# A change to a kernel

A Trainium2 kernel in Tile. Each change is traced through the code before it is run; then its result is given, and at the end why.

## The inputs

From the reference program:

~~~python
D_MODEL = 1024
BATCH = 1
SEQ = 256
DEPTH = 2
N_MIXERS = 2
N_CONV_LAYERS = (DEPTH + 1) // 2
N_ATTN_LAYERS = DEPTH // 2
N_HEADS = 16
HEAD_DIM = D_MODEL // N_HEADS
MOBA_BLOCK = 256
MOBA_TOP_K = 3
Q_CHUNK = 64
CONV_WIDTH = 31
D_FF = 4 * D_MODEL
N_MOD = 6
EPS = 1e-6
kernel_name = "hybrid_conv_moba_adaln_trunk"
_drawn_inputs = setup_inputs
def setup_inputs(seed: int = 0) -> dict:
    key = jax.random.key(seed)
    ks = iter(jax.random.split(key, 32))
    nrm = lambda shape, s: jax.random.normal(next(ks), shape, jnp.float32) * s
    D = D_MODEL
    return {
        "x": nrm((BATCH, SEQ, D), 1.0),
        "c": nrm((BATCH, D), 1.0),
        "ada_w": nrm((DEPTH, D, N_MOD * D), 0.5 * D ** -0.5),
        "ada_b": nrm((DEPTH, N_MOD * D), 0.02),
        "mix_norm_g": 1.0 + nrm((DEPTH, D), 0.1),
        "mlp_norm_g": 1.0 + nrm((DEPTH, D), 0.1),
        "conv_w_in": nrm((N_CONV_LAYERS, D, 2 * D), D ** -0.5),
        "conv_b_in": nrm((N_CONV_LAYERS, 2 * D), 0.02),
        "conv_dw": nrm((N_CONV_LAYERS, CONV_WIDTH, D), CONV_WIDTH ** -0.5),
        "conv_dw_b": nrm((N_CONV_LAYERS, D), 0.02),
        "conv_ln_g": 1.0 + nrm((N_CONV_LAYERS, D), 0.1),
        "conv_ln_b": nrm((N_CONV_LAYERS, D), 0.02),
        "conv_w_out": nrm((N_CONV_LAYERS, D, D), D ** -0.5),
        "conv_b_out": nrm((N_CONV_LAYERS, D), 0.02),
        "attn_w_qkv": nrm((N_ATTN_LAYERS, D, 3 * D), D ** -0.5),
        "attn_q_norm_g": 1.0 + nrm((N_ATTN_LAYERS, HEAD_DIM), 0.1),
        "attn_k_norm_g": 1.0 + nrm((N_ATTN_LAYERS, HEAD_DIM), 0.1),
        "attn_w_o": nrm((N_ATTN_LAYERS, D, D), D ** -0.5),
        "mlp_w1": nrm((DEPTH, D, D_FF), D ** -0.5),
        "mlp_w2": nrm((DEPTH, D_FF, D), D_FF ** -0.5),
    }
def setup_inputs(seed=0):
    import zlib
    import numpy as np
    out = dict(_drawn_inputs(seed))
    spreads = {}
    factors = {'conv_b_in': 8.0,
     'conv_dw_b': 7.632,
     'conv_ln_b': 8.0,
     'conv_b_out': 8.0,
     'attn_q_norm_g': 8.0,
     'attn_k_norm_g': 6.435}
    for name, (base, spread) in spreads.items():
        noise = np.random.default_rng([zlib.crc32(name.encode()), seed]).standard_normal(out[name].shape)
        drawn = base * np.exp(spread * noise) if base else spread * noise
        out[name] = __import__('jax').numpy.asarray(drawn.astype(out[name].dtype))
    for name, factor in factors.items():
        out[name] = (out[name] * factor).astype(out[name].dtype)
    return out
~~~

## The kernel

This version passes the check below. Parts that the changes do not touch are left out, as marked.

~~~python
from contextlib import ExitStack
import concourse.bass as bass
import concourse.tile as tile
from concourse import mybir
from concourse.masks import make_identity
from concourse._compat import with_exitstack
F32 = mybir.dt.float32
F32R = mybir.dt.float32r
I32 = mybir.dt.int32
AF = mybir.ActivationFunctionType
OP = mybir.AluOpType
AX = mybir.AxisListType
P = 128
S = 256
D = 1024
KT = D // P
FF = 4096
H = 16
DH = 64
TAPS = 31
EPS = 1e-6
NE = S + 2
POOL_KT = 3
PE_CONV = (2, 3, 4, 5, 6, 7)
@with_exitstack
def trunk(ctx, tc, x, c, ada_w, ada_b, mix_g, mlp_g, w_in, b_in, dw, dw_b, ln_g, ln_b, w_out, b_out,
          w_qkv, qn_g, kn_g, w_o, w1, w2, out):
    nc = tc.nc
    sy, act, dve, pool, pe = nc.sync, nc.scalar, nc.vector, nc.gpsimd, nc.tensor
    const = ctx.enter_context(tc.tile_pool(name="const", bufs=1))
    wp = ctx.enter_context(tc.tile_pool(name="wp", bufs=3))
    work = ctx.enter_context(tc.tile_pool(name="work", bufs=3))
    small = ctx.enter_context(tc.tile_pool(name="small", bufs=4))
    mmp = ctx.enter_context(tc.tile_pool(name="mmp", bufs=4, space=bass.MemoryType.PSUM))
    axp = ctx.enter_context(tc.tile_pool(name="axp", bufs=3, space=bass.MemoryType.PSUM))
    dram = ctx.enter_context(tc.tile_pool(name="dram", bufs=2, space=bass.MemoryType.DRAM))
    def aux(name):
        return axp.tile([P, 512], F32, name=name, tag="ax")
    def aux1(name):
        return axp.tile([P, 512], F32, name=name, tag="a1", bufs=1)
    def mm_bank(name):
        return mmp.tile([P, 512], F32, name=name, tag="mm")
    cctx = ExitStack()
    cp = cctx.enter_context(tc.tile_pool(name="conv", bufs=1))
    sctx = ExitStack()
    sp = sctx.enter_context(tc.tile_pool(name="start", bufs=1))
    ident = const.tile([P, P], F32, name="ident")
    make_identity(nc, ident)
    VEC, cols = {}, {}
    def v128(ap):
        return ap.rearrange("l (n p) -> (l n) p", p=P)
    def stage(name, parts, eng):
        rows = sp.tile([P, P], F32, name=name + "r")
        at = 0
        for nm, ap, n in parts:
            if ap.shape[-1] == P:
                eng.dma_start(rows[at:at + n, :], ap)
            else:
                for h in range(2):
                    eng.dma_start(rows[at:at + 1, h * DH:(h + 1) * DH], ap)
            VEC[nm] = (name, at)
            at += n
        return rows[:at]
    def stage_t(name, rows):
        n = rows.shape[0]
        ps = aux1("vt")
        pe.transpose(ps[:, :n], rows, ident[:n, :n])
        cols[name] = const.tile([P, n], F32, name=name)
        dve.tensor_copy(cols[name], ps[:, :n])
    def V(name, i=0, n=1):
        t, at = VEC[name]
        return cols[t][:, at + i:at + i + n]
    rows_a = stage("va", [("c", v128(c), 8)], sy)
    warm = small.tile([P, 1], F32, name="warm")
    dve.memset(warm, 0.0)
    act.activation(warm, warm, AF.Sigmoid)
    rows_b = stage("vb", [("mix", v128(mix_g), 16), ("adab", v128(ada_b), 96)], act)
    cond = const.tile([P, KT, 32], F32, name="cond")
    dve.memset(cond, 0.0)
    stage_t("va", rows_a)
    csig = small.tile([P, KT], F32, name="csig")
# ... lines 82 to 92 stand in the diff
    sel = const.tile([P, 32], F32, name="sel")
    dve.tensor_add(sel, ident[:, 0:32], ident[:, 32:64])
    dve.tensor_add(sel, sel, ident[:, 64:96])
    dve.tensor_add(sel, sel, ident[:, 96:128])
    xT = const.tile([P, KT, S], F32, name="xT")
    xh = const.tile([P, KT, NE], F32R, name="xh")
    xl = const.tile([P, KT, NE], F32R, name="xl")
    pool.memset(xh[:, :, S:].bitcast(F32), 0.0)
    pool.memset(xl[:, :, S:].bitcast(F32), 0.0)
    rs_ext = const.tile([P, NE], F32, name="rs_ext")
    dve.memset(rs_ext, 1.0)
    mod = const.tile([P, 2, 6, KT], F32, name="mod")
    gm = const.tile([P, 2, 2, KT], F32, name="gm")
    def rsqrt(v, n):
        y = small.tile([P, 16], F32, name="rsq_y", tag="rsq_y")[:, :n]
        t = small.tile([P, 16], F32, name="rsq_t", tag="rsq_t")[:, :n]
        i = small.tile([P, 16], I32, name="rsq_i", tag="rsq_i")[:, :n]
        dve.tensor_scalar(i, v.bitcast(I32), 1, None, op0=OP.logical_shift_right)
        dve.tensor_scalar(y.bitcast(I32), i, -1.0, float(0x5F3759DF), op0=OP.mult, op1=OP.add)
        for _ in range(3):
            dve.tensor_mul(t, y, y)
            dve.scalar_tensor_tensor(t, t, -0.5, v, op0=OP.mult, op1=OP.mult)
            dve.scalar_tensor_tensor(y, t, 1.5, y, op0=OP.add, op1=OP.mult)
        return y
    def raw():
        return wp.tile([P, 2048], F32, name="raw", bufs=5)
    def load(src):
        r = raw()
        sy.dma_start(r, src)
        return r
    def split(r, pool_kt=POOL_KT):
        wh = wp.tile([P, 2048], F32R, name="wh")
        wl = wp.tile([P, 2048], F32R, name="wl")
        act.copy(wh, r)
        m = 256 * (8 - pool_kt)
        dve.tensor_sub(wl[:, :m], r[:, :m], wh[:, :m].bitcast(F32))
        if pool_kt:
            pool.tensor_tensor(wl[:, m:], r[:, m:], wh[:, m:].bitcast(F32), op=OP.subtract)
        return wh, wl
    def wview(w, a):
        return w.rearrange("p (a b) -> p a b", a=a)
    def kmajor(src):
        return src.rearrange("(k p) n -> p k n", p=P)
    def mm3(ps, wh, wl, ah, al, start, stop, **kw):
        pe.matmul(ps, wh, ah, start=start, stop=False, **kw)
        pe.matmul(ps, wh, al, start=False, stop=False, **kw)
        pe.matmul(ps, wl, ah, start=False, stop=stop, **kw)
    def ada_finish(l, v, i0, rs):
        n = rs.shape[1] // P
        ps = aux1("adac")
        for i in range(n):
            pe.matmul(ps[:, i:i + 1], rs[:, i * P:(i + 1) * P], ones1, start=True, stop=True)
        m = mod[:, l, v, i0:i0 + n]
        dve.tensor_add(m, ps[:, :n], V("adab", 48 * l + 8 * v + i0, n))
# ... lines 147 to 186 stand in the diff
        for i in range(0, KT, 2):
            ps = aux("xtp")
            for j in range(2):
                for t in range(2):
                    pe.transpose(ps[:, j * S + t * P:j * S + (t + 1) * P], xt[:, t, (i + j) * P:(i + j + 1) * P], ident)
            act.copy(xT[:, i:i + 2, :].rearrange("p a b -> p (a b)"), ps)
        ps = aux("r0b")
        for t in range(2):
            pe.transpose(ps[:, t * P:(t + 1) * P], r0[:, t:t + 1].to_broadcast([P, P]), ident)
# ... lines 196 to 209 stand in the diff
            pe.matmul(ps[:, 32 * i:32 * i + 32], Dr[:, i, :], ident[:32, :32], start=True, stop=True)
        dve.tensor_copy(dq.rearrange("p a b -> p (a b)"), ps[:, :256])
        ps = aux1("dwp")
        for i in range(KT):
# ... lines 214 to 239 stand in the diff
        for q in range(8):
            for g in range(4):
                pe.matmul(ps[32 * g:32 * g + 32, :S], W[:, g, q, :], G[:, g, 4 * q:4 * q + S],
                          start=(q == 0), stop=(q == 7), tile_position=(0, 32 * g))
        act.activation(vT[:, i, :], ps[:, :S], AF.Identity, bias=V("dw_b", i))
    def conv_dve(i):
        u, v = UT[i], vT[:, i, :]
        dve.tensor_scalar(v, u[:, 0:S], dwT[:, i, 0:1], V("dw_b", i), op0=OP.mult, op1=OP.add)
        for t in range(1, TAPS):
# ... lines 249 to 351 stand in the diff
    def norm_shift(l, v):
        sh = mod[:, l, v, :]
        act.copy(xh[:, :, S], sh)
        dve.tensor_sub(xl[:, :, S], sh, xh[:, :, S].bitcast(F32))
    def norm_scale(acc):
        ps = aux("nss")
        for t in range(2):
            pe.matmul(ps[:, t:t + 1], acc[:, t * P:(t + 1) * P], onesD[:, 0:1], start=True, stop=True)
        v = small.tile([P, 2], F32, name="nv")
        dve.tensor_scalar(v, ps[:, :2], EPS, None, op0=OP.add)
        r = rsqrt(v, 2)
        ps = aux("nrs")
        for t in range(2):
            pe.transpose(ps[:, t * P:(t + 1) * P], r[:, t:t + 1].to_broadcast([P, P]), ident)
        dve.tensor_copy(rs_ext[:, :S], ps[:, :S])
    def kouter(src, ah, al, gate, l, m, between=None):
        banks = [mm_bank("ko") for _ in range(4)]
# ... lines 369 to 380 stand in the diff
        norm_shift(l, 3)
        for n in range(KT):
            dve.scalar_tensor_tensor(xT[:, n, :], o8[n], gate[:, n:n + 1], xT[:, n, :], op0=OP.mult, op1=OP.add)
# ... lines 384 to 391 stand in the diff
        def fill():
            for f in slots.pop(0) if slots else ():
                f()
        with tc.tile_pool(name=f"mlp{l}", bufs=1) as mp:
            sh = mp.tile([P, FF // P, S], F32R, name="sh")
            sl = mp.tile([P, FF // P, S], F32R, name="sl")
            for b in range(FF // 256):
                wh, wl = split(load(kmajor(w1[l, :, b * 256:(b + 1) * 256])), 5 if l == 0 else 4)
                for j in range(2):
                    f = 2 * b + j
                    ps = mm_bank("m1")
                    for k in range(KT):
# ... lines 404 to 410 stand in the diff
                    act.activation(s, s, AF.Square)
                    dve.tensor_copy(sh[:, f, :], s)
                    dve.tensor_sub(sl[:, f, :], s, sh[:, f, :].bitcast(F32))
                fill()
            acc = work.tile([P, S], F32, name="acc", bufs=2)
            for b in range(D // 256):
                ps = mm_bank("m2")
                for kc in range(4):
                    wh, wl = split(load(kmajor(w2[l, kc * D:(kc + 1) * D, b * 256:(b + 1) * 256])), 5 if l == 0 else 4)
                    for j in range(2):
                        for k in range(KT):
                            o = 256 * k + P * j
                            kk = kc * KT + k
                            mm3(ps[:, j * S:(j + 1) * S], wh[:, o:o + P], wl[:, o:o + P], sh[:, kk, :], sl[:, kk, :],
                                start=(kk == 0 and j == 0), stop=(kk == FF // P - 1), skip_group_check=True)
                    fill()
                for j in range(2):
                    n = 2 * b + j
                    dve.scalar_tensor_tensor(xT[:, n, :], ps[:, j * S:(j + 1) * S], mod[:, l, 5, n:n + 1], xT[:, n, :],
                                             op0=OP.mult, op1=OP.add)
                    if l == 0:
                        norm_prep(1, 0, n, acc)
                if l == 1:
                    po = aux("ot")
                    for j in range(2):
# ... lines 436 to 442 stand in the diff
            if l == 0:
                norm_shift(1, 0)
                norm_scale(acc)
    seq = [(0, 5), (1, 1), (1, 0), (1, 2), (1, 4)]
    seq = [lambda l=l, v=v, q=q: ada_dve(l, v, q) for l, v in seq for q in range(4)]
    slots = [[] for _ in range(32)]
    for n, f in enumerate(seq):
        slots[n * 30 // len(seq)].append(f)
    mlp(0, slots)
    with tc.tile_pool(name="attn", bufs=1) as ap:
        dist = ap.tile([P, 384], F32, name="dist")
        pool.iota(dist[:, 0:128], pattern=[[1, 128]], base=0, channel_multiplier=-1, allow_small_or_imprecise_dtypes=True)
        pool.iota(dist[:, 128:384], pattern=[[1, 256]], base=-128, channel_multiplier=-1,
                  allow_small_or_imprecise_dtypes=True)
        for a, w, base in ((0, 128, 0), (128, 256, 128)):
            pool.affine_select(dist[:, a:a + w], dist[:, a:a + w], pattern=[[-1, w]], base=base, channel_multiplier=1,
                               compare_op=OP.is_ge, fill=-1e30)
        slopes = ap.tile([P, H], F32, name="slopes")
        for h in range(H):
            pool.memset(slopes[:, h:h + 1], 2.0 ** (-8.0 * (h + 1) / H))
        oh = ap.tile([P, KT, S], F32R, name="oh")
        ol = ap.tile([P, KT, S], F32R, name="ol")
        qt = (slice(0, 128), slice(128, 384))
        def heads4(b, tx):
            q = [ap.tile([P, S], F32, name="q", bufs=4) for _ in range(2)]
            k = [ap.tile([P, S], F32, name="k", bufs=4) for _ in range(2)]
            v = [ap.tile([P, S], F32, name="v", bufs=4) for _ in range(2)]
            st = aux("st")
            for z, dst in ((0, q), (1, k)):
                for j in range(2):
# ... lines 473 to 484 stand in the diff
            kb = aux("kb")
            for n in range(4):
                pe.transpose(kb[:, n * P:(n + 1) * P], rb[:, 2 * n:2 * n + 2, :].rearrange("p a b -> p (a b)"), ident)
            for j in range(2):
                dve.scalar_tensor_tensor(k[j], k[j], gqk, kb[:, j * S:(j + 1) * S], op0=OP.mult, op1=OP.mult)
            pvt = aux("pvt")
            for j in range(2):
                t = tx[2, j]
                dve.tensor_scalar(v[j], t[:, :S], t[:, S:S + 1], None, op0=OP.add)
                for tt in range(2):
                    pe.transpose(pvt[:, (2 * j + tt) * P:(2 * j + tt + 1) * P], v[j][:, tt * P:(tt + 1) * P], ident)
            vt = ap.tile([P, 4, P], F32, name="vt", bufs=2)
            act.copy(vt.rearrange("p a b -> p (a b)"), pvt)
            po = None
            for j in range(2):
                for h in range(2):
                    hs = slice(h * DH, (h + 1) * DH)
                    hd = 4 * b + 2 * j + h
                    bias = ap.tile([P, 384], F32, name="bias", bufs=3)
                    pool.tensor_tensor(bias, dist, slopes[:, hd:hd + 1].to_broadcast([P, 384]), op=OP.mult)
                    ss = aux("ss")
                    pe.matmul(ss[:, 0:128], q[j][hs, 0:128], k[j][hs, 0:128], start=True, stop=False,
                              skip_group_check=True)
                    pe.matmul(ss[:, 128:384], q[j][hs, 128:256], k[j][hs, 0:256], start=False, stop=True,
                              skip_group_check=True)
                    p = ap.tile([P, 384], F32, name="p", bufs=4)
                    mx = small.tile([P, 2], F32, name="mx")
                    sm = small.tile([P, 2], F32, name="sm")
                    for tt in range(2):
                        o = 4 * j + 2 * tt + h
                        dve.scalar_tensor_tensor(p[:, qt[tt]], ss[:, qt[tt]], r[:, o:o + 1], bias[:, qt[tt]],
                                                 op0=OP.mult, op1=OP.add)
                        dve.tensor_reduce(mx[:, tt:tt + 1], p[:, qt[tt]], axis=AX.X, op=OP.max, negate=True)
                        act.activation(p[:, qt[tt]], p[:, qt[tt]], AF.Exp, bias=mx[:, tt:tt + 1],
                                       accum_out=sm[:, tt:tt + 1])
                    dve.reciprocal(sm, sm)
                    for tt in range(2):
                        dve.tensor_scalar(p[:, qt[tt]], p[:, qt[tt]], sm[:, tt:tt + 1], None, op0=OP.mult)
                    pt = aux("pt")
                    for n in range(3):
                        pe.transpose(pt[:, n * P:(n + 1) * P], p[:, n * P:(n + 1) * P], ident)
                    pT = ap.tile([P, 384], F32, name="pT", bufs=3)
                    act.copy(pT, pt[:, :384])
                    if po is None:
                        po = aux1("po")
                    oc = po[hs, j * S:(j + 1) * S]
                    pe.matmul(oc, vt[:, 2 * j, hs], pT[:, 0:256], start=(j == 0), stop=False, skip_group_check=True)
                    pe.matmul(oc[:, 128:256], vt[:, 2 * j + 1, hs], pT[:, 256:384], start=False, stop=True,
                              skip_group_check=True)
                i = 2 * b + j
                act.copy(oh[:, i, :], po[:, j * S:(j + 1) * S])
                dve.tensor_sub(ol[:, i, :], po[:, j * S:(j + 1) * S], oh[:, i, :].bitcast(F32))
        for b in range(4):
            tx = {}
            for z in range(3):
                wh, wl = split(load(kmajor(w_qkv[0, :, z * D + b * 256:z * D + (b + 1) * 256])), 5)
                for j in range(2):
                    ps = mm_bank("qkv")
                    for k in range(KT):
                        o = 256 * k + P * j
                        mm3(ps[:, :NE], wh[:, o:o + P], wl[:, o:o + P], xh[:, k, :], xl[:, k, :],
                            start=(k == 0), stop=(k == KT - 1))
                    t = ap.tile([P, NE], F32, name="tqkv", bufs=8)
                    dve.tensor_mul(t, ps[:, :NE], rs_ext)
                    tx[z, j] = t
            heads4(b, tx)
            ada_dve(1, 3, b)
        kouter(w_o[0], oh, ol, mod[:, 1, 2, :], 1, 1)
    mlp(1, [[lambda q=q: ada_dve(1, 5, q)] for q in range(4)])
_INS = ["x", "c", "ada_w", "ada_b", "mix_norm_g", "mlp_norm_g", "conv_w_in", "conv_b_in", "conv_dw", "conv_dw_b",
        "conv_ln_g", "conv_ln_b", "conv_w_out", "conv_b_out", "attn_w_qkv", "attn_q_norm_g", "attn_k_norm_g",
        "attn_w_o", "mlp_w1", "mlp_w2"]
_OUTS = [((1, 256, 1024), "float32")]
def kernel(**inputs):
    import numpy as np
    import concourse.bacc as bacc
    from concourse.bass_utils import run_bass_kernel_spmd
    nc = bacc.Bacc("TRN2", target_bir_lowering=False, num_devices=1)
    arrays, args = {}, []
    for name in _INS:
        a = np.ascontiguousarray(inputs[name])
        arrays[f"in_{name}_dram"] = a
        args.append(nc.dram_tensor(f"in_{name}_dram", a.shape, mybir.dt.from_np(a.dtype), kind="ExternalInput").ap())
    for i, (shape, dtype) in enumerate(_OUTS):
        args.append(nc.dram_tensor(f"out_{i}_dram", shape, mybir.dt.from_np(np.dtype(dtype)), kind="ExternalOutput").ap())
# ... lines 570 to 573 left out
~~~

## The check

Each version is built for the chip and then run in the instruction-level simulator with its race detector on. The run must end, and the outputs must be finite and agree with the reference within bounds. A version can fail by a data race, a semaphore race, a deadlock, NaN or inf, wrong values, a read of memory that it has not written, or a refusal by the build. The simulator fills memory that was never written with NaN and refuses most reads of bytes that still belong to an earlier tile. Tile gives a tile its slot at its first write; tiles of one tag take their slots in the order in which the code first writes them, while other ready work may be reordered; a deadlock over slots is found when the kernel is built. The race detector takes semaphore waits and drains, with what follows from them, as order. Queue order serves between TensorE's matmuls and transposes, except in the row-tile case below; on another engine it does not order a compute instruction's write after an earlier compute instruction's read, whatever the distance. It also counts as data races, when nothing orders them, two engines on one PSUM bank and 32-partition quadrant, reads included; two matmuls from different row tiles of one tiling mode into one bank and quadrant; and two Pool instructions in which different Q7 cores both read or both write the same 16 partitions, the cores being counted from each operand's start partition. A wait on an engine's compute instruction covers its earlier compute instructions. Most reads of SBUF or PSUM bytes last written under another tensor's name are refused, padding included.

## Change 1, to the kernel above

~~~diff
--- before.py
+++ after.py
@@ -82,11 +82,15 @@
     act.activation(csig, V("c", 0, KT), AF.Sigmoid)
     dve.tensor_mul(cond[:, :, 0], V("c", 0, KT), csig)
     stage_t("vb", rows_b)
+    ones4 = const.tile([P, P], F32, name="ones4")
+    dve.memset(ones4, 1.0 / 512)
     ones1 = const.tile([P, 1], F32, name="ones1")
     dve.memset(ones1, 1.0)
     onesD = const.tile([P, P], F32, name="onesD")
     dve.memset(onesD, 1.0 / D)
-    hsel = const.tile([P, 2], F32, name="hsel")
+    sel4 = const.tile([P, 4], F32, name="sel4")
+    dve.tensor_copy(sel4, ident[:, 0:P:32])
+    hsel = const.tile([P, 32], F32, name="hsel")
     dve.memset(hsel, 0.0)
     for h in range(2):
         dve.memset(hsel[h * DH:(h + 1) * DH, h:h + 1], 1.0 / DH)
@@ -147,40 +151,80 @@
         if v in (1, 4):
             g = V("mix" if v == 1 else "mlp", 8 * l + i0, n)
             dve.scalar_tensor_tensor(gm[:, l, v // 4, i0:i0 + n], m, 1.0, g, op0=OP.add, op1=OP.mult)
-    def ada_load(l, v, q):
-        return load(kmajor(ada_w[l, :, v * D + q * 256:v * D + (q + 1) * 256]))
-    def ada_pe(l, parts, tiles=None):
+    def ada_store(l, v, i0, n, ps):
+        m = mod[:, l, v, i0:i0 + n]
+        b = V("adab", 48 * l + 8 * v + i0, n)
+        if len(ps.shape) == 3:
+            dve.tensor_add(m.rearrange("p (a b) -> p a b", a=ps.shape[1]), ps,
+                           b.rearrange("p (a b) -> p a b", a=ps.shape[1]))
+        else:
+            dve.tensor_add(m, ps, b)
+        if v in (1, 4):
+            g = V("mix" if v == 1 else "mlp", 8 * l + i0, n)
+            dve.scalar_tensor_tensor(gm[:, l, v // 4, i0:i0 + n], m, 1.0, g, op0=OP.add, op1=OP.mult)
+    def ada_q(l, v, q, r):
+        r = wview(r, KT)
         ps = aux("ada")
-        for n, (v, q) in enumerate(parts):
-            r = wview(tiles[n] if tiles else ada_load(l, v, q), KT)
-            for k in range(KT):
-                g = k % 4
-                pe.matmul(ps[32 * g:32 * g + 32, 256 * n:256 * n + 256], cond[:, k, :], r[:, k, :], start=(k < 4),
-                          stop=(k >= 4), tile_position=(0, 32 * g), skip_group_check=True)
-        rs = work.tile([P, 512], F32, name="ada_s", bufs=2)
-        act.copy(rs, ps)
-        for n, (v, q) in enumerate(parts):
-            ada_finish(l, v, 2 * q, rs[:, 256 * n:256 * n + 256])
-    dve_acc = {}
-    def ada_dve(l, v, q):
-        r = wview(ada_load(l, v, q), KT)
-        if q % 2 == 0:
-            dve_acc[l, v] = work.tile([P, 512], F32, name="ada_a", bufs=2)
-        a = dve_acc[l, v][:, 256 * (q % 2):256 * (q % 2) + 256]
-        dve.tensor_scalar(a, r[:, 0, :], cond[:, 0, 0:1], None, op0=OP.mult)
-        for k in range(1, KT):
-            dve.scalar_tensor_tensor(a, r[:, k, :], cond[:, k, 0:1], a, op0=OP.mult, op1=OP.add)
-        if q % 2 == 1:
-            ada_finish(l, v, 2 * (q - 1), dve_acc[l, v])
+        for k in range(KT):
+            g = k % 4
+            pe.matmul(ps[32 * g:32 * g + 32, 0:256], cond[:, k, :], r[:, k, :], start=(k < 4), stop=(k >= 4),
+                      tile_position=(0, 32 * g), skip_group_check=True)
+        rs = work.tile([P, 256], F32, name="ada_s", bufs=2)
+        act.copy(rs, ps[:, :256])
+        pc = aux1("adac")
+        for i in range(2):
+            pe.matmul(pc[:, i:i + 1], rs[:, i * P:(i + 1) * P], ones1, start=True, stop=True)
+        ada_store(l, v, 2 * q, 2, pc[:, :2])
+    def gemv4(ps, vec32, r, first, last):
+        for g in range(4):
+            pe.matmul(ps[32 * g:32 * g + 32, 0:256], vec32, r[:, 256 * g:256 * g + 256], start=first, stop=last,
+                      tile_position=(0, 32 * g), skip_group_check=True)
+    def gemv4_cols(ps):
+        rs = work.tile([P, 256], F32, name="ada_s", bufs=2)
+        act.copy(rs, ps[:, :256])
+        pc = aux1("adac")
+        for i in range(2):
+            pe.matmul(pc[:, 4 * i:4 * i + 4], rs[:, i * P:(i + 1) * P], sel4, start=True, stop=True)
+        return pc[:, :8].rearrange("p (i g) -> p g i", i=2)
+    ada_ps = {}
+    def ada_load(l, v, kp):
+        return load(kmajor(ada_w[l, 2 * kp * P:(2 * kp + 2) * P, v * D:(v + 1) * D]))
+    def ada_pe(l, v, kp):
+        r = ada_load(l, v, kp)
+        if kp == 0:
+            ada_ps[l, v] = aux("ada")
+        for j in range(2):
+            gemv4(ada_ps[l, v], cond[:, 2 * kp + j, :], r[:, 1024 * j:1024 * j + 1024],
+                  kp == 0 and j == 0, kp == 3 and j == 1)
+        if kp == 3:
+            ada_store(l, v, 0, KT, gemv4_cols(ada_ps[l, v]))
+    def ada_dve(l, v, kp):
+        r = ada_load(l, v, kp)
+        if kp == 0:
+            ada_ps[l, v] = work.tile([P, D], F32, name="ada_a", bufs=2)
+        for c0 in (0, 512):
+            a = ada_ps[l, v][:, c0:c0 + 512]
+            for j in range(2):
+                k = 2 * kp + j
+                w = r[:, 1024 * j + c0:1024 * j + c0 + 512]
+                if k == 0:
+                    dve.tensor_scalar(a, w, cond[:, k, 0:1], None, op0=OP.mult)
+                else:
+                    dve.scalar_tensor_tensor(a, w, cond[:, k, 0:1], a, op0=OP.mult, op1=OP.add)
+        if kp == 3:
+            pc = aux1("adac")
+            for i in range(KT):
+                pe.matmul(pc[:, i:i + 1], ada_ps[l, v][:, i * P:(i + 1) * P], ones1, start=True, stop=True)
+            ada_store(l, v, 0, KT, pc[:, :KT])
     xnT = cp.tile([P, KT, S], F32, name="xnT")
     dq = cp.tile([P, KT, 32], F32, name="dq")
     dwT = cp.tile([P, KT, TAPS], F32, name="dwT")
-    vT = cp.tile([P, KT, S], F32, name="vT")
+    vT = None
     def start_x(xt):
         ssq = small.tile([P, 2], F32, name="ssq0")
-        junk = sp.tile([P, D], F32, name="junk")
+        junk = xnT.rearrange("p k s -> p (k s)")
         for t in range(2):
-            act.activation(junk, xt[:, t], AF.Square, accum_out=ssq[:, t:t + 1])
+            act.activation(junk[:, t * D:(t + 1) * D], xt[:, t], AF.Square, accum_out=ssq[:, t:t + 1])
         v0 = small.tile([P, 2], F32, name="v0")
         dve.tensor_scalar(v0, ssq, 1.0 / D, EPS, op0=OP.mult, op1=OP.add)
         r0 = rsqrt(v0, 2)
@@ -196,14 +240,14 @@
         for i in range(KT):
             dve.tensor_mul(xnT[:, i, :], xT[:, i, :], ps[:, :S])
     def conv_consts():
-        Dr = sp.tile([32, KT, P], F32, name="Dr")
+        Dr = sp.tile([32, KT, P], F32, name="Dr", tag="dw")
         pool.memset(Dr, 0.0)
         for g in range(4):
             for j in range(4):
                 n = 8 if j < 3 else 7
                 src = dw[0, j:j + 4 * (n - 1) + 1:4, :].rearrange("q (i c) -> q i c", c=P)
                 act.dma_start(Dr[8 * g:8 * g + n, :, 32 * j:32 * j + 32], src[:, :, 32 * g:32 * g + 32])
-        dwr = sp.tile([TAPS, D], F32, name="dwr")
+        dwr = sp.tile([TAPS, D], F32, name="dwr", tag="dw")
         pool.dma_start(dwr, dw[0])
         ps = aux1("dqp")
         for i in range(KT):
@@ -214,26 +258,22 @@
             pe.transpose(ps[:, TAPS * i:TAPS * (i + 1)], dwr[:, i * P:(i + 1) * P], ident[:TAPS, :TAPS])
         dve.tensor_copy(dwT.rearrange("p a b -> p (a b)"), ps[:, :KT * TAPS])
     UT = {}
-    def conv_tile(i, psa, psg):
+    def glu(i, psa, psg, ba, bg):
         sg = cp.tile([P, S], F32, name="sg", bufs=3)
-        act.activation(sg, psg, AF.Sigmoid, bias=V("b_in", 8 + i))
-        if i in PE_CONV:
-            u = cp.tile([P, 288], F32, name="u", bufs=3)
-        else:
-            u = cp.tile([P, 288], F32, name=f"u{i}")
-        pool.memset(u[:, 0:TAPS - 1], 0.0)
-        dve.scalar_tensor_tensor(u[:, TAPS - 1:TAPS - 1 + S], psa, V("b_in", i), sg, op0=OP.add, op1=OP.mult)
-        if i not in PE_CONV:
-            UT[i] = u
-            return
+        act.activation(sg, psg, AF.Sigmoid, bias=bg)
+        UT[i] = cp.tile([P, 288], F32, name=f"u{i}")
+        pool.memset(UT[i][:, 0:TAPS - 1], 0.0)
+        dve.scalar_tensor_tensor(UT[i][:, TAPS - 1:TAPS - 1 + S], psa, ba, sg, op0=OP.add, op1=OP.mult)
+    def conv_pe(i):
+        u = UT[i]
         du = dram.tile([P, 288], F32, name="du")
         sy.dma_start(du[:, :286], u[:, :286])
-        G = cp.tile([P, 4, 284], F32, name="G", bufs=2)
+        G = vp.tile([P, 4, 284], F32, name="G", bufs=2)
         pool.memset(G[96:128, :, 283:284], 0.0)
         for j in range(4):
             w = 284 if j < 3 else 283
             sy.dma_start(G[32 * j:32 * j + 32, :, :w], du.rearrange("(g c) x -> c g x", g=4)[:, :, j:j + w])
-        W = cp.tile([P, 4, 8, 32], F32, name="W", bufs=2)
+        W = vp.tile([P, 4, 8, 32], F32, name="W", bufs=2)
         pool.tensor_tensor(W, dq[:, i].rearrange("p (g q) -> p g q", g=4)[:, :, :, None].to_broadcast([P, 4, 8, 32]),
                            sel[:, None, None, :].to_broadcast([P, 4, 8, 32]), op=OP.mult)
         ps = aux("cv")
@@ -249,103 +289,145 @@
             dve.scalar_tensor_tensor(v, u[:, t:t + S], dwT[:, i, t:t + 1], v, op0=OP.mult, op1=OP.add)
     banks = [mm_bank("ci") for _ in range(4)]
     half = [b[:, j * S:(j + 1) * S] for b in banks for j in range(2)]
-    xt = sp.tile([P, 2, D], F32, name="xt")
-    at0 = {0: [ada_load(0, 1, 0)]}
-    sy.dma_start(xt, x[0].rearrange("(t p) d -> p t d", p=P))
-    at0[0].append(ada_load(0, 0, 0))
-    start_x(xt)
-    def load_in(kp):
-        r = raw()
+    xt = sp.tile([P, 2, D], F32, name="xt", tag="xt")
+    def load_q(v, q):
+        return load(kmajor(ada_w[0, :, v * D + q * 256:v * D + (q + 1) * 256]))
+    def load_in(kp, hf):
+        r = sp.tile([P, 2048], F32, name="keep", bufs=4) if hf == 0 else raw()
         for j in range(2):
             sy.dma_start(r[:, 1024 * j:1024 * j + 1024].rearrange("p (a n) -> p a n", a=2),
-                         w_in[0, (2 * kp + j) * P:(2 * kp + j + 1) * P, :].rearrange("p (a n) -> p a n", a=2)[:, :, :512])
+                         w_in[0, (2 * kp + j) * P:(2 * kp + j + 1) * P, :].rearrange("p (a n) -> p a n", a=2)
+                         [:, :, 512 * hf:512 * hf + 512])
         return r
-    def mod_h(kp):
-        ada_pe(0, ((1, kp), (0, kp)), at0[kp])
-        for i in (2 * kp, 2 * kp + 1):
-            h = cp.tile([P, S], F32, name="h", bufs=3)
-            dve.tensor_scalar(h, xnT[:, i, :], gm[:, 0, 0, i:i + 1], mod[:, 0, 0, i:i + 1], op0=OP.mult, op1=OP.add)
-            act.copy(xh[:, i, :S], h)
-            dve.tensor_sub(xl[:, i, :S], h, xh[:, i, :S].bitcast(F32))
-    mod_h(0)
+    def put_h(i, shift):
+        h = sp.tile([P, S], F32, name="h", bufs=3)
+        dve.tensor_scalar(h, xnT[:, i, :], gm[:, 0, 0, i:i + 1], shift, op0=OP.mult, op1=OP.add)
+        act.copy(xh[:, i, :S], h)
+        dve.tensor_sub(xl[:, i, :S], h, xh[:, i, :S].bitcast(F32))
+    def in_mm(kp, wh, wl, outs):
+        for n in (0, 4, 1, 5, 2, 6, 3, 7):
+            for j in range(2):
+                i = 2 * kp + j
+                o = 1024 * j + n * P
+                mm3(outs[n], wh[:, o:o + P], wl[:, o:o + P], xh[:, i, :S], xl[:, i, :S],
+                    start=(i == 0 and n % 2 == 0), stop=(i == KT - 1), skip_group_check=True)
+    zero = const.tile([P, 1], F32, name="zero")
+    dve.memset(zero, 0.0)
+    keep, rq = [], []
+    rq.append(load_q(1, 0))
+    sy.dma_start(xt, x[0].rearrange("(t p) d -> p t d", p=P))
+    start_x(xt)
+    def scale_h(q):
+        ada_q(0, 1, q, rq[q])
+        for i in (2 * q, 2 * q + 1):
+            put_h(i, zero)
+    scale_h(0)
     for kp in range(4):
-        wh, wl = split(load_in(kp), 0 if kp < 2 else POOL_KT)
+        keep.append(load_in(kp, 0))
+        wh, wl = split(keep[kp], 0 if kp < 2 else POOL_KT)
         if kp < 3:
-            at0[kp + 1] = [ada_load(0, v, kp + 1) for v in (1, 0)]
-            mod_h(kp + 1)
-        for j in range(2):
-            i = 2 * kp + j
-            for n in range(8):
-                o = 1024 * j + n * P
-                mm3(half[n], wh[:, o:o + P], wl[:, o:o + P], xh[:, i, :S], xl[:, i, :S],
-                    start=(i == 0 and n % 2 == 0), stop=(i == KT - 1), skip_group_check=True)
+            rq.append(load_q(1, kp + 1))
+            scale_h(kp + 1)
+        in_mm(kp, wh, wl, half)
         if kp == 1:
             rows_c = stage("vc", [("b_in", v128(b_in), 16), ("dw_b", v128(dw_b), 8), ("ln_g", v128(ln_g), 8),
                                   ("ln_b", v128(ln_b), 8), ("b_out", v128(b_out), 8), ("mlp", v128(mlp_g), 16),
                                   ("qn", qn_g, 1), ("kn", kn_g, 1)], pool)
             stage_t("vc", rows_c)
             conv_consts()
-    sctx.close()
+    ev = sp.tile([P, 8, S], F32, name="ev", tag="xt")
+    for b in range(4):
+        (act.copy if b % 2 else dve.tensor_copy)(ev[:, 2 * b:2 * b + 2, :].rearrange("p a b -> p (a b)"), banks[b])
+    banks = [mm_bank("ci") for _ in range(4)]
+    half2 = [b[:, j * S:(j + 1) * S] for b in banks for j in range(2)]
+    shp = cp.tile([P, KT, 32], F32, name="shp")
+    pool.memset(shp, 0.0)
+    psb = aux1("shw")
+    rq = [load_q(0, 0)]
+    def shift_h(q):
+        ada_q(0, 0, q, rq[q])
+        for i in (2 * q, 2 * q + 1):
+            put_h(i, mod[:, 0, 0, i:i + 1])
+        dve.tensor_copy(shp[:, 2 * q:2 * q + 2, 0], mod[:, 0, 0, 2 * q:2 * q + 2])
+    shift_h(0)
+    for kp in range(4):
+        wh, wl = split(load_in(kp, 1))
+        if kp < 3:
+            rq.append(load_q(0, kp + 1))
+            shift_h(kp + 1)
+        in_mm(kp, wh, wl, half2)
+        for j in range(2):
+            gemv4(psb, shp[:, 2 * kp + j, :], keep[kp][:, 1024 * j:1024 * j + 1024],
+                  kp == 0 and j == 0, kp == 3 and j == 1)
     gqk = const.tile([P, 1], F32, name="gqk")
     dve.scalar_tensor_tensor(gqk, V("qn"), DH ** -0.5, V("kn"), op0=OP.mult, op1=OP.mult)
+    bias0 = const.tile([P, 2, 2, 2], F32, name="bias0")
+    pc = gemv4_cols(psb).rearrange("p (a g) i -> p a g i", a=2)
+    for a in range(2):
+        dve.tensor_add(bias0[:, a], pc[:, a], V("b_in", 8 * a, 4).rearrange("p (g i) -> p g i", g=2))
+    bias0 = bias0.rearrange("p a g i -> p a (g i)")
     for i in range(4):
-        conv_tile(i, half[i], half[4 + i])
-    for i in range(4, 8):
-        r = raw()
-        for a in range(2):
-            sy.dma_start(r.rearrange("p (k a n) -> p k a n", k=KT, a=2)[:, :, a, :],
-                         kmajor(w_in[0, :, a * D + i * P:a * D + (i + 1) * P]))
-        wh, wl = split(r)
-        ps = mm_bank("ci")
-        for k in range(KT):
-            for a in range(2):
-                o = 256 * k + P * a
-                mm3(ps[:, a * S:(a + 1) * S], wh[:, o:o + P], wl[:, o:o + P], xh[:, k, :S], xl[:, k, :S],
-                    start=(k == 0 and a == 0), stop=(k == KT - 1), skip_group_check=True)
-        conv_tile(i, ps[:, 0:S], ps[:, S:2 * S])
-    for v in (2, 4):
-        for n in range(2):
-            ada_pe(0, ((v, 2 * n), (v, 2 * n + 1)))
-    gb = const.tile([P, KT], F32, name="gb")
-    dve.tensor_mul(gb, mod[:, 0, 2, :], V("b_out", 0, 8))
+        glu(i, ev[:, i, :], ev[:, 4 + i, :], bias0[:, 0, i:i + 1], bias0[:, 1, i:i + 1])
+    sctx.close()
+    vp = cctx.enter_context(tc.tile_pool(name="convw", bufs=1))
+    vT = vp.tile([P, KT, S], F32, name="vT")
     for i in range(KT):
-        dve.tensor_scalar(xT[:, i, :], xT[:, i, :], gb[:, i:i + 1], None, op0=OP.add)
+        if i >= 4:
+            glu(i, half2[i - 4], half2[i], V("b_in", i), V("b_in", 8 + i))
+        if i in PE_CONV:
+            conv_pe(i)
     for i in range(KT):
         if i not in PE_CONV:
             conv_dve(i)
     order = list(PE_CONV) + [i for i in range(KT) if i not in PE_CONV]
     mps = aux("mean")
-    for n, i in enumerate(order):
-        pe.matmul(mps[:, :S], onesD, vT[:, i, :], start=(n == 0), stop=(n == KT - 1))
+    for n, i in enumerate(order[:4]):
+        pe.matmul(mps[:, :S], ones4, vT[:, i, :], start=(n == 0), stop=(n == 3))
+    m0 = vp.tile([P, S], F32, name="m0")
+    act.copy(m0, mps[:, :S])
     vps = aux("var")
     for n, i in enumerate(order):
-        dve.tensor_sub(vT[:, i, :], vT[:, i, :], mps[:, :S])
-        sq = cp.tile([P, S], F32, name="sq", bufs=3)
+        dve.tensor_sub(vT[:, i, :], vT[:, i, :], m0)
+        sq = vp.tile([P, S], F32, name="sq", bufs=3)
         act.activation(sq, vT[:, i, :], AF.Square)
-        for t in range(2):
-            pe.matmul(vps[:, t:t + 1], sq[:, t * P:(t + 1) * P], onesD[:, 0:1], start=(n == 0 and t == 0),
-                      stop=(n == KT - 1), skip_group_check=True)
-    vv = small.tile([P, 2], F32, name="vv")
-    dve.tensor_scalar(vv, vps[:, :2], EPS, None, op0=OP.add)
-    rl = rsqrt(vv, 2)
+        for z, src in enumerate((vT[:, i, :], sq)):
+            for t in range(2):
+                pe.matmul(vps[:, 2 * z + t:2 * z + t + 1], src[:, t * P:(t + 1) * P], onesD[:, 0:1],
+                          start=(n == 0 and t == 0 and z == 0), stop=(n == KT - 1), skip_group_check=True)
+    vv = small.tile([P, 8], F32, name="vv")
+    dve.tensor_scalar(vv[:, :4], vps[:, :4], EPS, None, op0=OP.add)
+    dve.tensor_copy(vv[:, 0:2], vps[:, 0:2])
+    dve.tensor_mul(vv[:, 4:6], vv[:, 0:2], vv[:, 0:2])
+    dve.tensor_sub(vv[:, 6:8], vv[:, 2:4], vv[:, 4:6])
+    rl = rsqrt(vv[:, 6:8], 2)
     rps = aux("rps")
     for t in range(2):
-        pe.transpose(rps[:, t * P:(t + 1) * P], rl[:, t:t + 1].to_broadcast([P, P]), ident)
+        pe.transpose(rps[:, t * P:(t + 1) * P], vv[:, t:t + 1].to_broadcast([P, P]), ident)
+    for t in range(2):
+        pe.transpose(rps[:, S + t * P:S + (t + 1) * P], rl[:, t:t + 1].to_broadcast([P, P]), ident)
     lp = cctx.enter_context(tc.tile_pool(name="lnout", bufs=1))
     yh = lp.tile([P, KT, S], F32R, name="yh")
     yl = lp.tile([P, KT, S], F32R, name="yl")
     for i in range(KT):
-        dve.tensor_mul(vT[:, i, :], vT[:, i, :], rps[:, :S])
+        dve.tensor_sub(vT[:, i, :], vT[:, i, :], rps[:, :S])
+        dve.tensor_mul(vT[:, i, :], vT[:, i, :], rps[:, S:])
         act.activation(vT[:, i, :], vT[:, i, :], AF.Silu, bias=V("ln_b", i), scale=V("ln_g", i))
         dve.tensor_copy(yh[:, i, :], vT[:, i, :])
         dve.tensor_sub(yl[:, i, :], vT[:, i, :], yh[:, i, :].bitcast(F32))
+    for v in (2, 4):
+        for kp in range(4):
+            ada_pe(0, v, kp)
+    gb = const.tile([P, KT], F32, name="gb")
+    dve.tensor_mul(gb, mod[:, 0, 2, :], V("b_out", 0, 8))
+    for i in range(KT):
+        dve.tensor_scalar(xT[:, i, :], xT[:, i, :], gb[:, i:i + 1], None, op0=OP.add)
     def norm_prep(l, m, i, acc):
         if i == 0:
             act.activation(acc, xT[:, i, :], AF.Square)
         else:
             q = work.tile([P, S], F32, name="nsq")
             act.activation(q, xT[:, i, :], AF.Square)
-            dve.tensor_add(acc, acc, q)
+            pool.tensor_tensor(acc, acc, q, op=OP.add)
         g = gm[:, l, m, i:i + 1]
         act.activation(xh[:, i, :S], xT[:, i, :], AF.Copy, scale=g)
         dve.scalar_tensor_tensor(xl[:, i, :S], xT[:, i, :], g, xh[:, i, :S].bitcast(F32), op0=OP.mult, op1=OP.subtract)
@@ -369,12 +451,12 @@
         o8 = [b[:, j * S:(j + 1) * S] for b in banks for j in range(2)]
         for kp in range(4):
             wh, wl = split(load(kmajor(src[2 * kp * P:(2 * kp + 2) * P, :])))
-            for j in range(2):
+            nj = [(n, j) for j in range(2) for n in range(8)] if kp < 3 else [(n, j) for n in range(8) for j in range(2)]
+            for n, j in nj:
                 i = 2 * kp + j
-                for n in range(8):
-                    o = 1024 * j + n * P
-                    mm3(o8[n], wh[:, o:o + P], wl[:, o:o + P], ah[:, i, :], al[:, i, :],
-                        start=(i == 0 and n % 2 == 0), stop=(i == KT - 1), skip_group_check=True)
+                o = 1024 * j + n * P
+                mm3(o8[n], wh[:, o:o + P], wl[:, o:o + P], ah[:, i, :], al[:, i, :],
+                    start=(i == 0 and n % 2 == 0), stop=(i == KT - 1), skip_group_check=True)
         if between:
             between()
         acc = work.tile([P, S], F32, name="acc", bufs=2)
@@ -384,8 +466,8 @@
             norm_prep(l, m, n, acc)
         norm_scale(acc)
     def ada_late():
-        for n in range(2):
-            ada_pe(0, ((3, 2 * n), (3, 2 * n + 1)))
+        for kp in range(4):
+            ada_pe(0, 3, kp)
     kouter(w_out[0], yh, yl, mod[:, 0, 2, :], 0, 1, ada_late)
     cctx.close()
     def mlp(l, slots):
@@ -404,7 +486,7 @@
                         o = 256 * k + P * j
                         mm3(ps[:, :NE], wh[:, o:o + P], wl[:, o:o + P], xh[:, k, :], xl[:, k, :],
                             start=(k == 0), stop=(k == KT - 1))
-                    t = mp.tile([P, NE], F32, name="tx", bufs=4)
+                    t = mp.tile([P, NE], F32, name="tx", bufs=3)
                     dve.tensor_mul(t, ps[:, :NE], rs_ext)
                     s = mp.tile([P, S], F32, name="s2", bufs=4)
                     act.activation(s, t[:, :S], AF.Relu, bias=t[:, S:S + 1])
@@ -436,7 +518,7 @@
                         for t in range(2):
                             pe.transpose(po[:, t * 256 + j * P:t * 256 + (j + 1) * P],
                                          xT[:, 2 * b + j, t * P:(t + 1) * P], ident)
-                    o = mp.tile([P, 512], F32, name="ot", bufs=2)
+                    o = mp.tile([P, 512], F32, name="ot", bufs=1)
                     act.copy(o, po)
                     sy.dma_start(out[0, :, b * 256:(b + 1) * 256].rearrange("(t p) n -> p t n", p=P),
                                  o.rearrange("p (t n) -> p t n", t=2))
@@ -473,12 +555,18 @@
                     t = tx[z, j]
                     sq = ap.tile([P, S], F32, name="asq", bufs=4)
                     act.activation(sq, t[:, :S], AF.Square, bias=t[:, S:S + 1])
-                    for tt in range(2):
-                        o = 8 * z + 4 * j + 2 * tt
-                        pe.matmul(st[:, o:o + 2], sq[:, tt * P:(tt + 1) * P], hsel, start=True, stop=True)
+                    g = 2 * z + j
+                    pe.matmul(st[32 * g:32 * g + 32, :S], hsel, sq, start=True, stop=True, tile_position=(0, 32 * g),
+                              skip_group_check=True)
                     dve.tensor_scalar(dst[j], t[:, :S], t[:, S:S + 1], None, op0=OP.add)
+            sr = ap.tile([P, S], F32, name="sr", bufs=2)
+            act.copy(sr, st[:, :S])
+            st = aux("stt")
+            for tt in range(2):
+                pe.transpose(st[:, tt * P:(tt + 1) * P], sr[:, tt * P:(tt + 1) * P], ident)
             vs = small.tile([P, 16], F32, name="vs")
-            dve.tensor_scalar(vs, st[:, :16], EPS, None, op0=OP.add)
+            dve.tensor_scalar(vs.rearrange("p (g t h) -> p t g h", g=4, t=2),
+                              st[:, :S].rearrange("p (t g h) -> p t g h", t=2, g=4)[:, :, :, 0:2], EPS, None, op0=OP.add)
             r = rsqrt(vs, 16)
             rb = ap.tile([P, 8, DH], F32, name="rb", bufs=2)
             dve.tensor_copy(rb, r[:, 8:16, None].to_broadcast([P, 8, DH]))
~~~

### Trace

1. Hunks in order.
- Constants: `ones4` (1/512), `sel4` [P,4], `hsel` widened to [P,32].
- adaLN: new `ada_store`, `ada_q`, `gemv4`, `gemv4_cols`; `ada_pe` and `ada_dve` regrouped by K pair; tags `ada_s`, `ada_a`, PSUM `ax` and `a1`; `junk` becomes a view of `xnT`; `vT` deferred.
- `Dr` and `dwr` share tag `dw` (one slot).
- `conv_tile` split into `glu` and `conv_pe`; `u0..u7` in `cp`; `G`, `W` in `vp`.
- Input projection in two passes: `keep` (4 slots), `ev` on tag `xt`, second `mm` banks, `shp`, `psb = aux1("shw")`, `bias0`; layer norm rewritten; `gb` moved.
- `norm_prep` add moves to Pool.
- `kouter` order for kp=3; `ada_late`.
- `tx` 3 slots, `ot` 1 slot.
- Attention statistics through `st`, `sr`, `stt`.

2. Does SBUF hold? Bytes per partition, tiles rounded to 32, for the printed tiles: `const` 30048, `wp` 11×8192 = 90112, `work` 2048+8192+2048+3072 = 15360, `small` 4×512 = 2048; base 137568.
- Start phase: `cp` 8192+1024+992+3072+8×1152+1024 = 23520; `sp` 1536+4096+8192+32768+3072 = 49664; total 210752.
- Conv phase: base + 23520 + `vp` 29568 + `lnout` 16384 = 207040.
- MLP l=1: base + 65536+3168+4096+2048 = 212416.
- Attention: base + 68416 = 205984.
The Trainium skill, page "SBUF — State Buffer", gives about 208 KiB usable, which is 212992 bytes. All four totals are under it. For MLP l=1, growth is 2048+704 and savings are 1056+2048, so that peak falls by 352 bytes.

3. Shared tags `dw` and `xt`. `pool.memset(Dr, 0.0)` takes the `dw` slot. `pool.dma_start(dwr, dw[0])` needs its release, which follows the eight `dqp` matmuls. Those read `Dr` and `ident` only, so no cycle forms. `ev` waits for `xt`, whose last readers are the transposes and squares in `start_x`; both tiles are 8192 bytes. `junk` covers columns 0..2047 of `xnT`, under the same tile, and `dve.tensor_mul(xnT[:, i, :], ...)` overwrites it before `put_h` reads.

4. First pass flags in `in_mm`. Bank b holds n=2b and 2b+1. The order (0,4,1,5,2,6,3,7) puts each even n before its odd partner. At kp=0, n=0, j=0 has `start` and clears the bank's bits; n=0, j=1 accumulates; n=1, j=0 finds clear bits and overwrites. At kp=3 nothing starts. The Trainium skill, page "PSUM — Partial Sum Buffer", names this idiom: one start per bank and quadrant, with disjoint columns. The `ev` copies give each bank one engine (DVE for 0 and 2, ACT for 1 and 3).

5. Tag `a1` in the first pass. `aux1` returns `tag="a1", bufs=1`: one bank. First writes in code order: `vt` (va), `vt` (vb), `adac` q=0, q=1, q=2, `vt` (vc), `dqp`, `dwp`, `adac` q=3. Each tile is read out by a DVE instruction that needs no later `a1` tile, for example `dve.tensor_add(m, ps, b)`. The slot passes along the chain.

6. Tag `a1` in the second pass. Does `psb` keep the only slot while `ada_q` needs it? `psb = aux1("shw")` takes no slot at the call. By hand:
- `shift_h(0)`: `pc = aux1("adac")` is written, read by `ada_store`, released.
- kp=0: `shift_h(1)` writes and releases `adac` q=1. Then `gemv4(psb, shp[:, 0, :], ..., True, False)` is the first write of `psb`, which now owns the slot.
- kp=1: `shift_h(2)` calls `ada_q(0, 0, 2, rq[2])`, and `pe.matmul(pc[:, i:i + 1], rs[...], ones1, ...)` is the first write of a new `a1` tile. It comes after `psb` in code order, so it waits for the release of `psb`.
- The release follows all accessors of `psb`: the `gemv4` matmuls of kp=0, 1, 2, 3 and `act.copy(rs, ps[:, :256])` in `gemv4_cols(psb)`.
- kp=2: `gemv4` reads `shp[:, 4, :]` and `shp[:, 5, :]`. Column 0 there is written by `dve.tensor_copy(shp[:, 2 * q:2 * q + 2, 0], mod[:, 0, 0, 2 * q:2 * q + 2])` with q=2.
- `mod[:, 0, 0, 4:6]` is written by `ada_store` from `pc[:, :2]`, the `adac` tile of q=2.
So `adac` q=2 waits for the release of `psb`, the release waits for `gemv4` at kp=2, and that matmul waits through `shp` and `mod` for `adac` q=2. Tiles of one tag are first written in code order, so q=2 cannot move ahead of `psb`. The same loop recurs with q=3 and kp=3. The cycle holds on every schedule.

7. Other slots in that pass. `keep` has four tiles in four slots. The second `banks` wait for the `ev` copies, which need only pass-one matmuls. `ada` on `ax` (3 slots) and `ada_s` (2 slots) are released by the next copy or matmul. None of these breaks or precedes the cycle.

8. `bias0` indices. A `keep` row holds 512 value columns, then 512 gate columns, so g=0,1 are value and g=2,3 gate. `sel4` picks partitions 0, 32, 64, 96, giving `pc[p, 4i+g] = rs[32g, 128i+p]`. After `(a g)` and `(g i)` the tile number is 2g+i, matching `V("b_in", 8 * a, 4)`. Pass one used shift `zero`, so adding shift·W is the correct completion. `shp` and `hsel` are fully memset, so all 32 output partitions per column tile are written before the [128,256] copies.

9. `ada_pe` and `ada_dve`. `ada_ps` holds one `ax` bank over four kp trips with no other `ax` tile in between. `p g i` yields index 2g+i, matching `m` rearranged with a=4. In `ada_dve`, k=0 writes both 512 halves before k=1..7 read them. The `adac` tile appears only at kp=3, after `heads4` has read out `po`.

10. Layer norm. `m0` averages 512 channels. `vps[:, 0:2]` is the residual mean and `vps[:, 2:4]` the mean square; only n=0, z=0, t=0 starts. `vv[:, 0:2]` is rewritten without EPS, and `vv[:, 6:8]` = mean square + EPS − mean², the right variance. `rps` is read by DVE alone. The moved `gb` add still precedes `kouter`'s update of `xT`.

11. Remaining hunks. `pool.tensor_tensor(acc, acc, q, ...)` has SBUF operands, all from partition 0. In `kouter` the starts lie at kp=0 with even n first; kp=3 has none. In attention `vs` index is 4g+2t+h with g=2z+j, matching `o = 4 * j + 2 * tt + h` and `r[:, 8:16]` for k. `tx` and `ot` tiles are read once and released. Lines 570 to 573, the build call, are left out.

12. Weighing. Space fits, with the tightest phase slightly smaller than before, and the flags and indices trace correctly. The one fault found is the cycle of step 6 on the single `a1` slot. It is certain on every schedule and is found when the kernel is built, before any race or value check. The forecast is a deadlock.

Verdict before the run: it deadlocks (chance of passing: 3 in 100).

### Result

The version deadlocked.

~~~text
DeadlockException: Deadlock detected!
Tile adac_727 (needed by I-728, InstMatmult from kernel.py::176) is waiting for a slot of tag 'a1' of pool 'axp' (bufs=1); all of that tag's slots are held by shw_589.
Tile raw_1522 (needed by I-1523, InstDMACopy from kernel.py::125) is waiting for a slot of tag 'raw' (without tag= or offset=, a tile's tag is its name) of pool 'wp' (bufs=5); all of that tag's slots are held by raw_1464, raw_1475, raw_1485, raw_1495, raw_1511.
If the tiles on a line above must be live at the same time, raise bufs= for their tag or give some of them another tag.
  line 658, in kernel: with tile.TileContext(nc) as tc:
~~~

## Trying a fix

Step 6 of the trace found this fault. `shw_589` is `psb`, which holds the one `a1` bank; I-728, at line 176, is the waiting first write of `adac_727` in `ada_q`. A repair must write every `adac` before `psb`; the `raw` line names loads queued further back.

~~~diff
--- before.py
+++ after.py
@@ -357,4 +357,5 @@
             shift_h(kp + 1)
         in_mm(kp, wh, wl, half2)
+    for kp in range(4):
         for j in range(2):
             gemv4(psb, shp[:, 2 * kp + j, :], keep[kp][:, 1024 * j:1024 * j + 1024],
~~~

`psb` is now first written after the `adac` tile of q=3, and `gemv4_cols` copies it out before writing its own `adac`. The four `keep` tiles have four slots and stay valid until `sctx.close()`, so no space is added. The start and stop flags keep their order. The remaining risk is a fault in the conv or attention hunks that the deadlock hid; the traced indices and totals make a pass more likely than not. Chance of passing: 76 in 100.

The patched version passed the check.

The patched version passed, so no further fault showed in the check; it was not run on a chip, and no hunk was tested alone. The patch cures the cycle and keeps the change. In code order it gives up the interleaving of the `gemv4(psb, ...)` matmuls with the second pass, and the `keep` tiles stay in use until after it. The sentence above that a repair must write every `adac` before `psb` is too strict. The `adac` of `gemv4_cols(psb)` is still written after `psb`, and only the `adac` tiles on which the inputs of `psb` depend must come first while both share the one slot. Another place to mend is `psb` itself, with `aux`, whose tag has three slots.

## Why change 1 failed

The rule comes from the terms of the check and the message: a tile keeps its slot until all its accessors are done, and tiles of one tag are first written in code order. With one slot, no access to a tile may wait on a later tile of that tag. The earlier passing kernel also put `adac` on `a1`, but no printed `a1` tile there waited on a later one before its release.

On a chip. The build stops while the instructions are being ordered, so no program exists and nothing reaches a chip.

The trace in hindsight. Step 6 decided it, and its order of events holds on recount. Step 2 sums printed tiles only and assumes 32-byte rounding; its four totals recount as given. Step 11 notes that the build call is left out. The patched version passed, which settles for the check the fit claimed in step 2, the shared tags of step 3, the flags of step 4 and the indices of steps 8 to 11. Step 9 is wrong where it says that in `ada_dve` k=0 writes both 512 halves before k=1..7 read them. In the code k=1 reads the first half before k=0 writes the second; what holds is that k=0 writes each half before that half is read, so no fault follows. The trace named no second fault, and none showed.

To carry over. When a change adds a tile that stays open across loop trips, such as a PSUM accumulator, list every tile of the same tag first written between its first write and its last access. If every slot of the tag is held by tiles whose remaining accesses depend on a tile that still waits for a slot of that tag, the build deadlocks. With `bufs=1`, one open tile is enough.
